# A change to a kernel

A Trainium2 kernel in raw Bass. Each change is traced through the code before it is run; then its result is given, and at the end why.

## The inputs

From the reference program:

~~~python
D_MODEL = 1024
BATCH = 1
SEQ = 256
DEPTH = 2
DEC_BATCH = 8
DEC_SEQ = 1
PAST_LEN = 1024
PAGE_SIZE = 128
HEAD_DIM = 128
ROPE_THETA = 500000.0
EPS = 1e-6
QBLK = 128
NEG = -1e30
N_EVEN = (DEPTH + 1) // 2
N_ODD = DEPTH // 2
A_HEADS = 4
A_QK_DIM = HEAD_DIM // 2
A_WIDTH = A_HEADS * HEAD_DIM
B_HEADS = 4
B_WIDTH = B_HEADS * HEAD_DIM
IDX_HEADS = 4
IDX_DIM = 64
IDX_TOPK = 256
C_HEADS = 4
C_WIDTH = C_HEADS * HEAD_DIM
CMP_BLK = 32
CMP_STRIDE = 16
CMP_HIDDEN = 256
SEL_BLK = 64
N_SEL = 16
C_WINDOW = 512
FORCE_BONUS = 1e4
D_PAIRS = ((128, 1), (512, 4), (2048, 16))
D_HEADS = 4
D_WIDTH = D_HEADS * HEAD_DIM
EVEN_SPLITS = (A_WIDTH, A_WIDTH, A_WIDTH, A_WIDTH, B_WIDTH, HEAD_DIM, HEAD_DIM, B_WIDTH, IDX_HEADS * IDX_DIM, IDX_DIM, IDX_HEADS)
E_EVEN = sum(EVEN_SPLITS)
ODD_SPLITS = (C_WIDTH, HEAD_DIM, HEAD_DIM, HEAD_DIM, HEAD_DIM, HEAD_DIM, HEAD_DIM, 3 * C_HEADS, C_WIDTH) + (D_WIDTH,) * (3 * len(D_PAIRS)) + (D_WIDTH,)
E_ODD = sum(ODD_SPLITS)
~~~

The reference program's inputs, by name, type and shape:

~~~text
x_prompt: float32 [1, 256, 1024]
x_sample: float32 [8, 1, 1024]
cache_a_k: float32 [1, 80, 128, 4, 2, 64]
cache_a_v: float32 [1, 80, 128, 4, 128]
cache_b_k: float32 [1, 80, 128, 128]
cache_b_v: float32 [1, 80, 128, 128]
cache_b_idx: float32 [1, 80, 128, 64]
cache_c_cmp_k: float32 [1, 80, 128, 128]
cache_c_cmp_v: float32 [1, 80, 128, 128]
cache_c_sel_k: float32 [1, 80, 128, 128]
cache_c_sel_v: float32 [1, 80, 128, 128]
state_c_win_k: float32 [1, 8, 512, 128]
state_c_win_v: float32 [1, 8, 512, 128]
state_d_k0: float32 [1, 8, 128, 4, 128]
state_d_v0: float32 [1, 8, 128, 4, 128]
state_d_k1: float32 [1, 8, 512, 4, 128]
state_d_v1: float32 [1, 8, 512, 4, 128]
state_d_k2: float32 [1, 8, 1024, 4, 128]
state_d_v2: float32 [1, 8, 1024, 4, 128]
page_table: int32 [8, 8]
pre_norm: float32 [2, 1024]
post_norm: float32 [2, 1024]
w_in_even: float32 [1, 1024, 3652]
w_out_even: float32 [1, 1024, 1024]
diff_lambda: float32 [1, 4, 64]
w_in_odd: float32 [1, 1024, 6924]
w_out_odd: float32 [1, 1024, 1024]
cmp_pos: float32 [1, 2, 32, 128]
cmp_w1: float32 [1, 2, 32, 128, 256]
cmp_w2: float32 [1, 2, 256, 128]
~~~

## The kernel

This version passes the check below. Parts that the changes do not touch are left out, as marked.

~~~python
import math
from contextlib import ExitStack
import numpy as np
import concourse.bass as bass
from concourse import mybir
F32 = mybir.dt.float32
I32 = mybir.dt.int32
ALU = mybir.AluOpType
ACT = mybir.ActivationFunctionType
AX = mybir.AxisListType
D = 1024
KT = D // 128
HD = 128
H = 4
NB = 8
L = 1024
PAGE = 128
ROWS = 8
SUB = PAGE // ROWS
# ... lines 20 to 24 left out
EVEN = dict(qa=0, ka=512, va=1024, ga=1536, qb=2048, kb=2560, vb=2688, gb=2816, qi=3328, ki=3584, wi=3648)
E_EVEN = 3652
ODD = dict(qc=0, kcr=512, vcr=640, ksel=768, vsel=896, kwin=1024, vwin=1152, gl=1280, gc=1292, gd=6412)
# ... lines 28 to 30 left out
PAIRS = ((128, 1), (512, 4), (2048, 16))
DW = tuple(min(w, L) for w, _ in PAIRS)
DN = tuple(w // d for w, (_, d) in zip(DW, PAIRS))
CB, CS, CH = 32, 16, 256
NC_S, NC_P = 63, 15
NSEL = 17
# ... lines 37 to 43 stand in the diff
SLOTS = 3
SLOT = 4096
# ... lines 46 to 56 left out
def constants():
    c = np.zeros((128, N_CONST), np.float32)
    def put(name, a):
        at, n = CONST[name]
        c[:a.shape[0], at:at + n] = a
# ... lines 62 to 79 left out
    put("e64", b[:, None] == np.arange(64)[None] // 8)
    put("e32", b[:, None] == np.arange(32)[None] // 4)
    r = np.arange(64)
    put("hm64", r[:, None] % 8 == b[None])
# ... lines 84 to 92 stand in the diff
    put("overlap", (cs < ss + 64) & (cs + CB > ss))
    j = np.arange(NSEL)
    put("bonus", np.broadcast_to(np.where((j == 0) | (j >= NSEL - 2), 1e4, 0.0), (8, NSEL)))
    put("sub", p[:, None] % SUB)
# ... lines 97 to 99 left out
        self.full, self.free, self.view, self.banks = full, free, view, banks
        self.made = self.read = 0
# ... lines 102 to 106 left out
    def arrive(self, k=1):
        at = self.read % self.banks
        self.read += k
        self.reading = self.view[:, at * 512:(at + k) * 512]
        return self.read
def ap(view, *dims, at=0):
    return bass.AP(view.tensor, view.offset + at, [list(view.ap[0])] + [list(d) for d in dims])
def build(nc, ins, outs):
    ctx = ExitStack()
    with ctx:
# ... lines 117 to 119 left out
        def sem(name):
            if name not in sems:
                sems[name] = ctx.enter_context(nc.semaphore(name))
            return sems[name]
        const = sb("const", [128, N_CONST])
        def C(name, rows=128):
            at, n = CONST[name]
            return const[0:rows, at:at + n]
# ... lines 128 to 132 left out
        X = sb("X", [128, 3, D])
        NW = sb("NW", [128, D])
        PD = sb("PD", [128, 2048])
# ... lines 136 to 143 left out
        SM = sb("SM", [128, 2, 768])
        HR = [SM[:, 0, 0:512], PD[:, 0:512]]
        HS = [SM[0:8, 0, 0:512], PD[0:8, 512:1024]]
        SA = sb("SA", [128, 512])
# ... lines 148 to 150 left out
        VC = sb("VC", [64, NB, HD])
# ... lines 152 to 160 left out
        small = sb("small", [64, 64])
        PN = sb("PN", [64, 3, 8])
        PNT = sb("PNT", [8, 3, 64])
# ... lines 164 to 168 left out
        T = Ring(sem("T_full"), sem("T_free"), psum[:, 0:1024], 2)
# ... lines 170 to 172 left out
        O = Ring(sem("O_full"), sem("O_free"), psum[:, 3072:4096], 2)
        items, place, released = [], {}, {}
        def item(name, queue, parts):
            place[name] = (len(items) % SLOTS, None)
            items.append((name, queue, parts))
# ... lines 178 to 182 left out
        def chunks(l):
            return [(c, min(512, width[l] - c)) for c in range(0, width[l], 512)]
        def weights(kind, l, w, cs):
            for c, n in cs:
                src = w[0].rearrange("(k p) n -> p k n", p=128)[:, :, c:c + n]
                item(f"{kind}{l}_{c}", "sp", [("w", src, n)])
        def gathered(name, cache, cols, per_slot):
            for s in range(0, NB, per_slot):
                item(f"{name}_{s // per_slot}", "pool",
                     [("gather", cache, b, (b - s) * ROWS * cols, ROWS * cols) for b in range(s, s + per_slot)])
        def w1(tag, kv, half):
# ... lines 194 to 199 stand in the diff
            weights("win", 0, w_in[0], [c])
            if i >= 2:
                gathered_one("ak", ins["cache_a_k"], i - 2)
        gathered_one("ak", ins["cache_a_k"], 6)
# ... lines 204 to 210 left out
        gathered("av", ins["cache_a_v"], 512, 1)
        gathered("bk", ins["cache_b_k"], HD, 4)
        gathered("bv", ins["cache_b_v"], HD, 4)
# ... lines 214 to 219 stand in the diff
                        w1("w1p", kv, half)
        gathered("ck", ins["cache_c_sel_k"], HD, 4)
# ... lines 222 to 231 stand in the diff
        for i, (n, queue, parts) in enumerate(items):
            s = f"slot_{'loaded' if queue == 'sp' else 'gathered'}{i % SLOTS}"
            arrived[s] = arrived.get(s, 0) + 16 * len(parts)
            arrival[n] = (sem(s), arrived[s])
        def slot_of(name):
            s = order[name] % SLOTS
            return ring[:, s * SLOT:(s + 1) * SLOT]
        level, seen, marks, latest = {}, {}, {}, [None, 0]
        def count(s, by=1):
            level[s.name] = level.get(s.name, 0) + by
            latest[:] = [s, level[s.name]]
            return level[s.name]
        def due(who, name, k=1):
            seen[who, name] = seen.get((who, name), 0) + k
            return seen[who, name]
        def mark(name, s, value):
            marks[name] = (s, value)
        def release(name, s, value):
            released[name] = (s, value)
# ... lines 251 to 338 left out
        def stream(eng, i, name, parts):
            wait_slot(eng, i)
            slot = ring[:, (i % SLOTS) * SLOT:(i % SLOTS + 1) * SLOT]
            arrived = arrival[name][0]
            for part in parts:
                if part[0] == "w":
                    _, src, n = part
                    eng.dma_start(ap(slot[:, 0:1], [n, KT], [1, n]), src).then_inc(arrived, 16)
                elif part[0] == "full":
                    _, src = part
                    a, b = src.shape[1:]
                    eng.dma_start(ap(slot[:, 0:1], [b, a], [1, b]), src).then_inc(arrived, 16)
                elif part[0] == "rows":
                    _, src, n = part
                    eng.dma_start(ap(slot[0:n, 0:1], [512, NB], [1, 512]), src).then_inc(arrived, 16)
                else:
                    _, cache, b, at, n = part
                    rows = bass.AP(cache.tensor, cache.offset, [[n, cache.shape[1] * SUB], [1, n]])
# ... lines 357 to 372 left out
        def state(l, name, c, n):
# ... lines 374 to 382 left out
            rows = o.shape[2]
# ... lines 384 to 388 left out
        for name, c in (("c_cmp_k", "kcr"), ("c_cmp_v", "vcr"), ("c_sel_k", "ksel"), ("c_sel_v", "vsel"),
                        ("c_win_k", "kwin"), ("c_win_v", "vwin")):
            state(1, name, ODD[c], 128)
        for g in range(3):
            state(1, f"d_k{g}", ODD[f"kd{g}"], 512)
# ... lines 394 to 400 stand in the diff
            for b in range(NB):
                m = kept * n // 16
                MOVES.append((bass.AP(dst.tensor, dst.offset + b * new * n, [[m, 16], [1, m]]),
                              bass.AP(src.tensor, src.offset + (b * old + old - kept) * n, [[m, 16], [1, m]])))
        block = ctx.enter_context(nc.Block())
        @block.tensor
        def _(pe):
            mm = nc.tensor.matmul
# ... lines 409 to 411 left out
            def folded(kv, tag, lhs, m, rs=range(CB)):
                pe.wait_ge(T.free, T.claim())
                out = T.filling
                for r in rs:
                    if r % 16 == 0:
                        pe.wait_ge(*arrival[f"{tag}{kv}_{r // 16}"])
# ... lines 418 to 429 left out
            def compress(kv):
                pe.wait_ge(P.free, P.claim(2))
                out = P.filling
                for r in range(CB):
                    if r % 16 == 0:
                        pe.wait_ge(*arrival[f"w1s{kv}_{r // 16}"])
# ... lines 436 to 605 left out
            def dec_scores(name, per_slot, tiles, w, masked):
# ... lines 607 to 616 left out
                for i in range(len(jobs) + 1):
                    if i < len(jobs):
                        b, half = jobs[i]
                        pe.wait_ge(*arrival[f"{name}_{b // per_slot}"])
                        slot = slot_of(f"{name}_{b // per_slot}")
# ... lines 622 to 646 left out
            def dec_new_T(rows, n):
                pe.wait_ge(T.free, T.claim())
                tp = T.filling
                for g in range(n):
                    last = tr(tp[0:8, g * rows:(g + 1) * rows], PN[0:rows, g, :])
                last.then_inc(T.full, 1)
            def spread(kind):
# ... lines 654 to 672 stand in the diff
                if new_query:
                    dec_query(z, q, HD, k, HD)
                else:
# ... lines 676 to 678 left out
                    pe.wait_ge(T.free, T.made)
# ... lines 680 to 690 left out
            def cache_rows(kv, halves=(0, 1)):
                for half in halves:
                    pe.wait_ge(*arrival[f"rows{kv}_{half}"])
                    slot = slot_of(f"rows{kv}_{half}")
# ... lines 695 to 703 left out
                pe.wait_ge(T.free, T.made)
            def broadcast_query(zs, q, b):
                pe.wait_ge(O.free, O.claim())
                out = O.filling
                mm(out[:, :], ap(C("one8", 8)[:, b:b + 1], [0, 128]), zs[0:8, q:q + 512],
                   start=True, stop=True).then_inc(O.full, 1)
            def decode(z, zs):
                dec_query(zs, ODD["qc"], HD, None, 0)
                pe.wait_ge(P.free, P.made)
# ... lines 713 to 723 left out
                mm(out[0:8, 0:NSEL], small[0:NC_S, 24:32], C("overlap", NC_S), start=True, stop=True)\
                    .then_inc(O.full, 1)
                pe.wait_ge(sem("dec_pd"), due("pe", "dec_pd"))
# ... lines 727 to 734 stand in the diff
                yield
                yield from dec_shared(zs, "c", 4, 8, None, ODD["ksel"], ODD["vsel"], True, False, 4)
                yield from dec_shared(zs, "w", 8, 4, None, ODD["kwin"], ODD["vwin"], False, False, 8)
                yield PAUSE
                pe.wait_ge(O.free, O.claim())
# ... lines 740 to 750 stand in the diff
                for g in range(3):
                    last = tr(out[0:32, g * 128:g * 128 + DN[g]], SA[0:DN[g], g * 32:(g + 1) * 32])
# ... lines 753 to 756 left out
                yield PAUSE
                pe.wait_ge(sem("dec_pd"), due("pe", "dec_pd"))
# ... lines 759 to 772 stand in the diff
                last.then_inc(O.full, 1)
                release("dv_2", O.full, O.made)
                yield PAUSE
                spread("d")
                pe.wait_ge(Q.free, Q.made)
# ... lines 778 to 784 left out
            for l in (0, 1):
                z, zs = zt[l], zt[l][2]
                if l == 0:
# ... lines 788 to 859 left out
                    dec_probs_T(64, [(r * 128, 128) for r in range(ROWS)])
                    dec_new_T(64, 1)
                    second(1, hid, 512, NB, NC_S)
# ... lines 863 to 878 stand in the diff
                    pe.wait_ge(sem("own_mask"), due("pe", "own_mask"))
                    mm(out[0:32, 0:1], C("e32", 8), small[0:8, 50:51], start=True, stop=True).then_inc(O.full, 1)
# ... lines 881 to 886 stand in the diff
                        pe.wait_ge(T.free, T.claim())
# ... lines 888 to 892 left out
                        pe.wait_ge(T.free, T.made)
# ... lines 894 to 910 left out
                pe.wait_ge(T.free, T.made)
# ... lines 912 to 915 left out
                if l == 0:
                    to_xT(1, "xn", lambda t, k: PD[:, k * 128:(k + 1) * 128], 2)
                    pe.wait_ge(T.free, T.made)
        @block.scalar
        def _(eng):
            act = nc.scalar.activation
            copy = nc.scalar.copy
# ... lines 923 to 1087 left out
            def dec_pd(tiles):
# ... lines 1089 to 1091 left out
                copy(ap(PD[:, 0:1], [256, tiles], [36, NB], [1, H]),
                     ap(tp[:, 0:1], [32, tiles], [4, NB], [1, H])).then_inc(T.free, 1)
                eng.wait_ge(T.free, count(T.free))
            def dec_new(rows, n, s):
                eng.wait_ge(T.full, T.arrive())
                tp = T.reading
                copy(PNT[:, 0:n, 0:rows], ap(tp[0:8, 0:1], [rows, n], [1, rows])).then_inc(T.free, 1)
                eng.wait_ge(T.free, count(T.free))
                eng.sem_inc(sem(s), 1)
                count(sem(s))
            def dec_shared(tiles, n, new_query):
                if new_query:
                    dec_query(HD, True)
                else:
                    eng.wait_ge(T.full, T.arrive())
                    tp = T.reading
                    copy(KN[:, :], tp[:, 0:8]).then_inc(T.free, 1)
# ... lines 1109 to 1118 left out
            def decode():
# ... lines 1120 to 1123 left out
                tp = T.reading
                eng.wait_ge(sem("pd_zero"), due("act", "pd_zero"))
# ... lines 1126 to 1132 stand in the diff
                eng.sem_inc(sem("dec_pd"), 1)
                count(sem("dec_pd"))
                yield PAUSE
                yield PAUSE
                yield
# ... lines 1138 to 1145 stand in the diff
                tp = T.reading
                eng.wait_ge(sem("pd_zero"), due("act", "pd_zero"))
                for g in range(3):
                    n = DN[g]
                    signal, by = (T.free, 1) if g == 2 else (sem("act_chain"), 1)
                    copy(ap(PD[0:n, g * 256:g * 256 + 1], [36, NB], [1, H]),
                         ap(tp[0:n, g * 32:g * 32 + 1], [4, NB], [1, H])).then_inc(signal, by)
# ... lines 1153 to 1168 left out
            copy(posT[:, :], tp[:, 0:64]).then_inc(T.free, 1)
# ... lines 1170 to 1177 left out
            for l in (0, 1):
                z, zs = zt[l], zt[l][2]
# ... lines 1180 to 1281 left out
        def _(eng):
            V = nc.vector
            tt, ts, stt = V.tensor_tensor, V.tensor_scalar, V.scalar_tensor_tensor
            mul, add, sub = ALU.mult, ALU.add, ALU.subtract
# ... lines 1286 to 1293 left out
                tt(ap(tmp, [w, heads], [half, 2], [1, half]), both, sin, mul).then_inc(sem("dve_chain"), 1)
                eng.wait_ge(sem("dve_chain"), count(sem("dve_chain")))
                tt(both, both, cos, mul).then_inc(sem("dve_chain"), 1)
                eng.wait_ge(sem("dve_chain"), count(sem("dve_chain")))
                tt(lo, lo, ap(RT[0:n, half:half + 1], [w, heads], [1, half]), sub).then_inc(sem("dve_chain"), 1)
                eng.wait_ge(sem("dve_chain"), count(sem("dve_chain")))
                tt(hi, hi, ap(RT[0:n, 0:1], [w, heads], [1, half]), add).then_inc(sem("dve_chain"), 1)
                eng.wait_ge(sem("dve_chain"), count(sem("dve_chain")))
# ... lines 1302 to 1304 left out
                    tt(y, x, x, mul).then_inc(sem("dve_chain"), 1)
                    eng.wait_ge(sem("dve_chain"), count(sem("dve_chain")))
                    ts(y, y, 0.044715, 1.0, mul, add).then_inc(sem("dve_chain"), 1)
                    eng.wait_ge(sem("dve_chain"), count(sem("dve_chain")))
                    tt(y, y, x, mul).then_inc(sem("dve_chain"), 1)
                    eng.wait_ge(sem("dve_chain"), count(sem("dve_chain")))
# ... lines 1311 to 1314 left out
                    ts(y, y, 1.0, 0.5, add, mul).then_inc(sem("dve_chain"), 1)
                    eng.wait_ge(sem("dve_chain"), count(sem("dve_chain")))
                    tt(x, x, y, mul).then_inc(sem("dve_chain"), 1)
                    eng.wait_ge(sem("dve_chain"), count(sem("dve_chain")))
# ... lines 1319 to 1327 left out
                V.reciprocal(r, x).then_inc(sem("dve_chain"), 1)
                eng.wait_ge(sem("dve_chain"), count(sem("dve_chain")))
                tt(x, r, r, mul).then_inc(sem("dve_chain"), 1)
                eng.wait_ge(sem("dve_chain"), count(sem("dve_chain")))
                tt(x, x, ms, mul).then_inc(sem("dve_chain"), 1)
                eng.wait_ge(sem("dve_chain"), count(sem("dve_chain")))
                ts(x, x, -0.5, 1.5, mul, add).then_inc(sem("dve_chain"), 1)
                eng.wait_ge(sem("dve_chain"), count(sem("dve_chain")))
                tt(r, r, x, mul).then_inc(sem("dve_chain"), 1)
                eng.wait_ge(sem("dve_chain"), count(sem("dve_chain")))
                return r
            def xn(l, t):
# ... lines 1340 to 1344 left out
                stt(PD[0:n, 0:1024], X[0:n, t, :], r, NWP[0:n, :], mul, mul).then_inc(sem("xn"), 1)
                eng.wait_ge(sem("xn"), count(sem("xn")))
            def gate(l, name):
                c = (EVEN if l == 0 else ODD)[name]
                for t, (_, n) in enumerate(TOK):
                    eng.sem_inc(sem("gate_next"), 1)
# ... lines 1351 to 1353 left out
                    ts(SM[0:n, 0, 0:512], SM[0:n, 0, 0:512], 1.0, 0.5, add, mul).then_inc(sem("dve_chain"), 1)
                    eng.wait_ge(sem("dve_chain"), count(sem("dve_chain")))
                    tt(g, g, SM[0:n, 0, 0:512], mul).then_inc(sem("dve_chain"), 1)
                    eng.wait_ge(sem("dve_chain"), count(sem("dve_chain")))
                    if name == "gc":
                        eng.wait_ge(sem("gl_tanh"), due("dve", "gl_tanh"))
                        g = zt[l][t][0:n, ODD["gl"]:ODD["gl"] + 12]
                        ts(g, g, 1.0, 0.5, add, mul).then_inc(sem("dve_chain"), 1)
                        eng.wait_ge(sem("dve_chain"), count(sem("dve_chain")))
# ... lines 1363 to 1366 left out
            def score_a(b):
                eng.wait_ge(*arrival[f"ak_{b}"])
                slot = slot_of(f"ak_{b}")
# ... lines 1370 to 1372 left out
                tt(kv3, kv3, ap(o[:, 0:1], [0, ROWS], [1, 512]), mul).then_inc(O.free, 1)
                eng.wait_ge(O.free, count(O.free))
                V.tensor_reduce(ap(SA[:, b * 8:b * 8 + 1], [64, ROWS], [1, 8]),
                                ap(slot[:, 0:1], [512, ROWS], [64, 8], [1, 64]), AX.X, add)\
# ... lines 1377 to 1382 stand in the diff
                if n >= 2:
# ... lines 1384 to 1392 left out
            def combine(u, n):
# ... lines 1394 to 1396 left out
                V.reciprocal(stat[:, 16:18], den).then_inc(sem("dve_chain"), 1)
                eng.wait_ge(sem("dve_chain"), count(sem("dve_chain")))
                ts(stat[:, 17:18], stat[:, 17:18], lam[:, 5:6], None, mul).then_inc(sem("dve_chain"), 1)
                eng.wait_ge(sem("dve_chain"), count(sem("dve_chain")))
                ts(x[:, nk:2 * nk], x[:, nk:2 * nk], stat[:, 17:18], None, mul).then_inc(sem("dve_chain"), 1)
                eng.wait_ge(sem("dve_chain"), count(sem("dve_chain")))
                stt(x[:, 0:nk], x[:, 0:nk], stat[:, 16:17], x[:, nk:2 * nk], mul, add).then_inc(sem("diffs"), 1)
# ... lines 1404 to 1416 left out
                V.reciprocal(r, den).then_inc(sem("dve_chain"), 1)
                eng.wait_ge(sem("dve_chain"), count(sem("dve_chain")))
# ... lines 1419 to 1421 left out
                        .then_inc(sem("dve_chain"), 1)
                    eng.wait_ge(sem("dve_chain"), count(sem("dve_chain")))
                if kind == "cmp":
                    ts(r, r, C("cmpok")[:, t:t + 1], None, mul).then_inc(sem("dve_chain"), 1)
                    eng.wait_ge(sem("dve_chain"), count(sem("dve_chain")))
# ... lines 1427 to 1437 left out
                    tt(acc, acc, RT[:, 0:128 * k], add).then_inc(sem("dve_chain"), 1)
                    eng.wait_ge(sem("dve_chain"), count(sem("dve_chain")))
# ... lines 1440 to 1442 left out
                    tt(g, g, RT[:, 0:128 * k], mul).then_inc(sem("dve_chain"), 1)
                    eng.wait_ge(sem("dve_chain"), count(sem("dve_chain")))
# ... lines 1445 to 1457 left out
                    V.max(w8, work).then_inc(sem("dve_chain"), 1)
                    eng.wait_ge(sem("dve_chain"), count(sem("dve_chain")))
                    V.match_replace(work, w8, work, -BIG).then_inc(sem("dve_chain"), 1)
                    eng.wait_ge(sem("dve_chain"), count(sem("dve_chain")))
# ... lines 1462 to 1465 left out
                V.tensor_tensor_reduce(out=small[0:32, 0:8], in0=o[0:32, 0:8], in1=C("bm32", 32), scale=1.0,
                                       scalar=0.0, op0=mul, op1=add, accum_out=dst)\
                    .then_inc(O.free, 1)
                eng.wait_ge(O.free, count(O.free))
            def dec_soft(rows, src, n, scale, own):
                k, o = own
                m = n - k
                if src is not None:
                    bank = S if l == 0 else Q
                    ts(SR[l][0:rows, 0:m], src, -scale, None, mul).then_inc(bank.free, 2)
                    eng.wait_ge(bank.free, count(bank.free, 2))
                if k:
                    ts(SR[l][0:rows, m:n], o, -scale, None, mul).then_inc(sem("dve_chain"), 1)
                    eng.wait_ge(sem("dve_chain"), count(sem("dve_chain")))
                V.tensor_reduce(stat[0:rows, 20:21], SR[l][0:rows, 0:n], AX.X, ALU.min).then_inc(sem("dec_scaled"), 1)
                eng.wait_ge(sem("dec_scaled"), count(sem("dec_scaled")))
                eng.wait_ge(sem("dec_exp"), due("dve", "dec_exp"))
                V.reciprocal(stat[0:rows, 22:23], stat[0:rows, 21:22]).then_inc(sem("dve_chain"), 1)
                eng.wait_ge(sem("dve_chain"), count(sem("dve_chain")))
            def dec_new(rows, cols, bm):
                for g, c in enumerate(cols):
                    ts(PN[0:rows, g, :], bm, SR[l][0:rows, c:c + 1], None, mul).then_inc(sem("dve_chain"), 1)
                    eng.wait_ge(sem("dve_chain"), count(sem("dve_chain")))
            def zero_pd():
                V.memset(PD[:, :], 0.0).then_inc(sem("pd_zero"), 1)
                eng.wait_ge(sem("pd_zero"), count(sem("pd_zero")))
# ... lines 1492 to 1500 stand in the diff
            def dec_finish(kind, z):
# ... lines 1502 to 1508 left out
                elif kind in ("cmp", "c", "w"):
# ... lines 1510 to 1516 left out
                    if kind != "cmp":
                        tt(acc, acc, dst, add).then_inc(sem("dve_chain"), 1)
                        eng.wait_ge(sem("dve_chain"), count(sem("dve_chain")))
# ... lines 1520 to 1523 left out
            def dec_shared(kind, z, tiles, masked):
                n = tiles * 128
                dec_own(HD, small[0:32, 8:9])
                if kind == "b":
                    tt(small[0:32, 8:9], small[0:32, 8:9], small[0:32, 51:52], add).then_inc(sem("dve_chain"), 1)
                    eng.wait_ge(sem("dve_chain"), count(sem("dve_chain")))
# ... lines 1530 to 1537 left out
                    .then_inc(sem("dve_chain"), 1)
                eng.wait_ge(sem("dve_chain"), count(sem("dve_chain")))
                dec_new(32, [n], C("bm32", 32))
                eng.sem_inc(sem("dec_probs"), 1)
# ... lines 1542 to 1549 left out
            def decode(zs):
# ... lines 1551 to 1553 left out
                ts(SR[l][0:32, 0:NC_S], SR[l][0:32, 0:NC_S], stat[0:32, 22:23], None, mul)\
                    .then_inc(sem("dec_probs"), 1)
                eng.wait_ge(sem("dec_probs"), count(sem("dec_probs")))
# ... lines 1557 to 1563 stand in the diff
                eng.wait_ge(O.full, O.arrive())
                o = O.reading
                imp = RT[0:8, 0:NSEL]
                tt(imp, o[0:8, 0:NSEL], C("bonus", 8), add).then_inc(O.free, 1)
                eng.wait_ge(O.free, count(O.free))
                fill(topk(imp, 16, stat[0:8, 32:40]))
                ts(imp, imp, -2e38, NEG, ALU.is_gt, mul).then_inc(sem("dve_chain"), 1)
                eng.wait_ge(sem("dve_chain"), count(sem("dve_chain")))
                V.tensor_copy(ap(SR[l][0:8, 0:1], [128, ROWS], [8, 16], [1, 8]),
                              ap(imp[:, 0:1], [0, ROWS], [1, 16], [0, 8]))\
                    .then_inc(sem("dve_chain"), 1)
                eng.wait_ge(sem("dve_chain"), count(sem("dve_chain")))
# ... lines 1576 to 1578 left out
                eng.sem_inc(sem("dec_mask"), 1)
# ... lines 1580 to 1583 left out
                for g in range(3):
                    q, k = ODD[f"qd{g}"], ODD[f"kd{g}"]
                    tt(HR[l][0:8], zs[0:8, q:q + 512], zs[0:8, k:k + 512], mul).then_inc(sem("dve_chain"), 1)
                    eng.wait_ge(sem("dve_chain"), count(sem("dve_chain")))
# ... lines 1588 to 1591 left out
                eng.sem_inc(sem("own_d"), 1)
# ... lines 1593 to 1596 left out
                tt(ap(small[0:32, 0:1], [4, 3], [1, H]), ap(o[0:32, 0:1], [4, 3], [1, H]),
                   ap(C("hm32", 32)[:, 0:1], [0, 3], [1, H]), mul).then_inc(O.free, 1)
                eng.wait_ge(O.free, count(O.free))
# ... lines 1600 to 1626 stand in the diff
                eng.wait_ge(sem("dve_chain"), count(sem("dve_chain")))
                for g in range(3):
# ... lines 1629 to 1636 left out
                eng.sem_inc(sem("dec_probs"), 1)
# ... lines 1638 to 1645 left out
            ts(index[:, :], ptab[:, :], float(SUB), C("sub"), mul, add).then_inc(sem("index"), 1)
# ... lines 1647 to 1653 left out
            V.memset(small[:, :], 0.0).then_inc(sem("dve_chain"), 1)
# ... lines 1655 to 1670 left out
            ts(lam[:, 5:6], lam[:, 4:5], LAM_INIT, -1.0, add, mul).then_inc(sem("dve_chain"), 1)
            eng.wait_ge(sem("dve_chain"), count(sem("dve_chain")))
            ts(coef[:, 0:1], C("mone", 64), lam[0:64, 5:6], None, mul).then_inc(sem("dve_chain"), 1)
            eng.wait_ge(sem("dve_chain"), count(sem("dve_chain")))
            tt(coef[:, 1:2], coef[:, 0:1], C("mzero", 64), add).then_inc(sem("dve_chain"), 1)
            eng.wait_ge(sem("dve_chain"), count(sem("dve_chain")))
            for l in (0, 1):
                z, zs = zt[l], zt[l][2]
                n_chunks = len(chunks(l))
                for i in range(n_chunks):
# ... lines 1681 to 1685 left out
                    if l == 0 and i == 1:
                        tt(RT[0:8, 0:256], zs[0:8, 0:256], zs[0:8, 512:768], mul).then_inc(sem("dve_chain"), 1)
# ... lines 1688 to 1691 left out
                        tt(RT[0:8, 0:256], zs[0:8, 256:512], zs[0:8, 768:1024], mul).then_inc(sem("dve_chain"), 1)
# ... lines 1693 to 1698 left out
                        V.tensor_tensor_reduce(out=small[0:64, 0:8], in0=o[0:64, 0:8], in1=C("hm64", 64), scale=1.0,
                                               scalar=0.0, op0=mul, op1=add, accum_out=small[0:64, 11:12])\
                            .then_inc(O.free, 1)
# ... lines 1702 to 1707 stand in the diff
                        for kv in range(2):
                            gelu(hx, x2, False)
# ... lines 1710 to 1718 left out
                        eng.sem_inc(sem("kcp_roped"), 1)
                        count(sem("kcp_roped"))
                eng.sem_inc(sem("roped"), 1)
                count(sem("roped"))
                mark(f"roped{l}", *latest)
                if l == 0:
# ... lines 1725 to 1731 left out
                    ts(small[0:32, 16:24], C("bm32", 32), small[0:32, 10:11], None, mul).then_inc(sem("dve_chain"), 1)
# ... lines 1733 to 1740 left out
                    ts(SR[l][0:32, 1024:1025], small[0:32, 9:10], 0.0, None, ALU.max).then_inc(sem("relu_rows"), 1)
                    eng.wait_ge(sem("relu_rows"), count(sem("relu_rows")))
                    eng.sem_inc(sem("scores_a"), 1)
# ... lines 1744 to 1870 left out
                for t in range(3):
                    eng.sem_inc(sem("mix"), 1)
                    count(sem("mix"))
                eng.sem_inc(sem("y_free"), 1)
                count(sem("y_free"))
                mark(f"mixed{l}", *latest)
                for t, (_, n) in enumerate(TOK):
# ... lines 1878 to 1881 left out
                    tt(X[0:n, t, :], X[0:n, t, :], Y[t][0:n], add).then_inc(sem("x_next"), 1)
# ... lines 1883 to 1887 left out
        def _(sp):
            small_in = sem("const_in")
            for out, src in SMALL:
                sp.dma_start(out, src, allow_slow_non_contiguous=True).then_inc(small_in, 16)
            def load_norm(dst, name, l, s):
                w = ins[name][l]
                sp.dma_start(dst, bass.AP(w.tensor, w.offset, [[0, 128], [1, D]])).then_inc(sem(s), 16)
# ... lines 1895 to 1897 left out
            for i, (name, queue, parts) in enumerate(items):
                if queue == "sp":
                    stream(sp, i, name, parts)
                if name == "wout0_512":
                    sp.wait_ge(*marks["mixed0"])
                    load_norm(NWP, "pre_norm", 1, "pre_in")
                if name == "win1_2048":
# ... lines 1905 to 1911 stand in the diff
            for t in range(2):
                sp.wait_ge(*marks[f"x_done1_{t}"])
                sp.dma_start(outs["y_prompt"][0, t * 128:(t + 1) * 128, :], X[:, t, :]).then_inc(sem("out1"), 16)
            sp.wait_ge(*marks["x_done1_2"])
            sp.dma_start(outs["y_sample"].rearrange("b o d -> b (o d)"), X[0:8, 2, :]).then_inc(sem("out1"), 16)
            sp.wait_ge(sem("out1"), 48)
            sp.wait_ge(sem("out0"), 16 * (len(OUTS0) + len(OUTS1)))
            sp.wait_ge(sem("moved"), 16 * len(MOVES))
        @block.gpsimd
        def _(pool):
            pool.wait_ge(sem("index"), 1)
            moves = list(MOVES)
# ... lines 1924 to 1932 stand in the diff
            for dst, src in moves:
                pool.dma_start(dst, src).then_inc(sem("moved"), 16)
# ... lines 1935 to 1958 left out
def kernel(**inputs):
# ... lines 1960 to 1962 left out
    arrays, ins, outs = {}, {}, {}
    for name in NAMES + ("const",):
        a = constants() if name == "const" else np.ascontiguousarray(inputs[name])
        arrays[f"in_{name}"] = a
        ins[name] = nc.dram_tensor(f"in_{name}", a.shape, mybir.dt.from_np(a.dtype), kind="ExternalInput").ap()
    shapes = out_shapes()
    for name, shape in shapes:
        outs[name] = nc.dram_tensor(f"out_{name}", shape, F32, kind="ExternalOutput").ap()
# ... lines 1971 to 1973 left out
~~~

## The check

Each version is built for the chip and then run in the instruction-level simulator with its race detector on. The run must end, and the outputs must be finite and agree with the reference within bounds. A version can fail by a data race, a semaphore race, a deadlock, NaN or inf, wrong values, a read of memory that it has not written, or a refusal by the build. The simulator fills memory that was never written with NaN and refuses most reads of bytes that still belong to an earlier tile.

## Change 1, to the kernel above

~~~diff
--- before.py
+++ after.py
@@ -37,7 +37,9 @@
 WIN = 512
 TOPK_P, TOPK_S = 64, 256
 CMP_AT = 4
+SCORE_D = {7: 0, 10: 1, 13: 2}
 STEPS = 3
+MOVES_EARLY = 22
 PAUSE, END = "pause", "end"
 LAM_INIT = 0.8 - 0.6 * math.exp(0.0)
 GELU_C = math.sqrt(2.0 / math.pi)
@@ -84,9 +86,8 @@
     put("bm64", r[:, None] // 8 == b[None])
     put("mzero", (r[:, None] % 2 == 0))
     put("mone", (r[:, None] % 2 == 1))
-    r = np.arange(32)
-    put("hm32", r[:, None] % 4 == np.arange(4)[None])
-    put("bm32", r[:, None] // 4 == b[None])
+    put("hm32", p[:, None] % 4 == np.arange(4)[None])
+    put("bm32", p[:, None] % 32 // 4 == b[None])
     put("one8", np.eye(8))
     put("fold", p[:, None] % 32 == np.arange(16)[None])
     cs, ss = np.arange(NC_S)[:, None] * CS, np.arange(NSEL)[None] * 64
@@ -194,6 +195,9 @@
             src = ins["cmp_w1"][0, kv, half * 16:half * 16 + 16].rearrange("r d h -> d r h")
             item(f"{tag}{kv}_{half}", "sp", [("full", src)])
         gathered("rows0", ins["cache_c_cmp_k"], HD, 4)
+        def d_rows(kv, g):
+            src = ins[f"state_d_{kv}{g}"][0].rearrange("b (n j) h e -> n j b (h e)", j=PAIRS[g][1])[:, 0]
+            item(f"d{kv}_{g}", "sp", [("rows", src, DN[g])])
         def gathered_one(name, cache, b):
             item(f"{name}_{b}", "pool", [("gather", cache, b, 0, ROWS * 512)])
         for i, c in enumerate(chunks(0)):
@@ -214,6 +218,8 @@
         weights("wout", 0, w_out[0], [(0, 512), (512, 512)])
         for i, c in enumerate(chunks(1)):
             weights("win", 1, w_in[1], [c])
+            if i in SCORE_D:
+                d_rows("k", SCORE_D[i])
             if i == CMP_AT:
                 for kv in range(2):
                     for half in range(2):
@@ -222,10 +228,8 @@
         gathered("cv", ins["cache_c_sel_v"], HD, 4)
         for n, w in (("wk", "state_c_win_k"), ("wv", "state_c_win_v")):
             item(n + "_0", "sp", [("full", ins[w][0].rearrange("b (p r) d -> p b (r d)", r=4))])
-        for kv in "kv":
-            for g, (_, d) in enumerate(PAIRS):
-                src = ins[f"state_d_{kv}{g}"][0].rearrange("b (n j) h e -> n j b (h e)", j=d)[:, 0]
-                item(f"d{kv}_{g}", "sp", [("rows", src, DN[g])])
+        for g in range(3):
+            d_rows("v", g)
         weights("wout", 1, w_out[1], [(0, 512), (512, 512)])
         order = {n: i for i, (n, _, _) in enumerate(items)}
         arrival, arrived = {}, {}
@@ -394,7 +398,7 @@
             state(1, f"d_v{g}", ODD[f"vd{g}"], 512)
         OUTS0, OUTS1 = OUTS[0], OUTS[1]
         MOVES = []
-        for name, n in [(f"d_{kv}{g}", 512) for g in range(3) for kv in "kv"] + [("c_win_k", 128), ("c_win_v", 128)]:
+        for name, n in [(f"d_{kv}{g}", 512) for g in (2, 1, 0) for kv in "kv"] + [("c_win_k", 128), ("c_win_v", 128)]:
             src, dst = ins["state_" + name], outs["s_" + name]
             old, new = src.shape[2], dst.shape[2]
             kept = new - 1
@@ -654,19 +658,21 @@
                 pe.wait_ge(sem("dec_head"), due("pe", "dec_head"))
                 pe.wait_ge(O.free, O.claim())
                 out = O.filling
-                mm(out[0:8, :], C("bm32", 32), HR[l][0:32], start=True, stop=True).then_inc(O.full, 1)
+                mm(out[0:8, :], C("bm32"), HR[l], start=True, stop=True).then_inc(O.full, 1)
             def dec_values(name, per_slot, tiles, z, v):
                 pe.wait_ge(sem("dec_pd"), due("pe", "dec_pd"))
                 pe.wait_ge(O.free, O.claim())
                 out = O.filling
+                mm(out[0:32, 0:HD], PNT[0:8, 0, 0:32], z[0:8, v:v + HD], start=True, stop=False)
                 for b in range(NB):
                     pe.wait_ge(*arrival[f"{name}_{b // per_slot}"])
                     slot = slot_of(f"{name}_{b // per_slot}")
                     for r in range(tiles):
                         c = ((b % per_slot) * tiles + r) * HD
-                        last = mm(out[0:32, 0:HD], PD[:, r * 256 + b * 32:r * 256 + b * 32 + 32],
-                                  slot[:, c:c + HD], start=b == 0 and r == 0, stop=False)
-                mm(out[0:32, 0:HD], PNT[0:8, 0, 0:32], z[0:8, v:v + HD], start=False, stop=True).then_inc(O.full, 1)
+                        g = 32 * (r % 4)
+                        last = mm(out[g:g + 32, 0:HD], PD[:, r * 256 + b * 32:r * 256 + b * 32 + 32],
+                                  slot[:, c:c + HD], start=b == 0 and 0 < r < 4, stop=b == NB - 1 and r >= tiles - 4)
+                last.then_inc(O.full, 1)
                 for s in range(NB // per_slot):
                     release(f"{name}_{s}", O.full, O.made)
             def dec_shared(z, name, per_slot, tiles, q, k, v, masked, new_query, vper):
@@ -727,8 +733,9 @@
                 pe.wait_ge(O.free, O.claim())
                 out = O.filling
                 for b in range(NB):
-                    last = mm(out[0:32, 0:HD], PD[0:NC_S, b * 32:b * 32 + 32], VC[0:NC_S, b, :],
-                              start=b == 0, stop=b == NB - 1)
+                    g = 32 * (b % 4)
+                    last = mm(out[g:g + 32, 0:HD], PD[0:NC_S, b * 32:b * 32 + 32], VC[0:NC_S, b, :],
+                              start=b < 4, stop=b >= NB - 4)
                 last.then_inc(O.full, 1)
                 yield PAUSE
                 spread("cmp")
@@ -740,11 +747,6 @@
                 out = O.filling
                 pe.wait_ge(sem("own_d"), due("pe", "own_d"))
                 mm(out[0:32, 0:12], C("e32", 8), small[0:8, 32:44], start=True, stop=True).then_inc(O.full, 1)
-                for g in range(3):
-                    for b in range(NB):
-                        broadcast_query(zs, ODD[f"qd{g}"], b)
-                        if b % 2:
-                            yield
                 pe.wait_ge(sem("scores_d"), due("pe", "scores_d"))
                 pe.wait_ge(Q.free, Q.claim(2))
                 out = Q.filling
@@ -759,14 +761,17 @@
                 pe.wait_ge(O.free, O.claim())
                 out = O.filling
                 for g in range(3):
+                    mm(out[32 * g:32 * g + 32, :], PNT[0:8, g, 0:32], zs[0:8, ODD[f"vd{g}"]:ODD[f"vd{g}"] + 512],
+                       start=True, stop=False)
+                for g in range(3):
                     pe.wait_ge(*arrival[f"dv_{g}"])
                     slot = slot_of(f"dv_{g}")
                     n = DN[g]
                     for b in range(NB):
-                        mm(out[0:32, :], PD[0:n, g * 256 + b * 32:g * 256 + b * 32 + 32],
-                           slot[0:n, b * 512:(b + 1) * 512], start=g == 0 and b == 0, stop=False)
-                    last = mm(out[0:32, :], PNT[0:8, g, 0:32], zs[0:8, ODD[f"vd{g}"]:ODD[f"vd{g}"] + 512],
-                              start=False, stop=g == 2)
+                        c = 32 * (b % 4)
+                        last = mm(out[c:c + 32, :], PD[0:n, g * 256 + b * 32:g * 256 + b * 32 + 32],
+                                  slot[0:n, b * 512:(b + 1) * 512], start=g == 0 and b == 3,
+                                  stop=g == 2 and b >= NB - 4)
                     if g < 2:
                         last.then_inc(sem("dv_used"), 1)
                         release(f"dv_{g}", sem("dv_used"), g + 1)
@@ -863,16 +868,20 @@
                     pe.wait_ge(sem("pd_pairs"), due("pe", "pd_pairs"))
                     pe.wait_ge(O.free, O.claim())
                     out = O.filling
+                    mm(out[0:32, :], PNT[0:8, 1, 0:32], zs[0:8, EVEN["va"]:EVEN["va"] + 512], start=True, stop=False)
                     for b in range(NB):
                         pe.wait_ge(*arrival[f"av_{b}"])
                         slot = slot_of(f"av_{b}")
                         for r in range(ROWS):
-                            last = mm(out[0:32, :], PD[:, r * 256 + b * 32:r * 256 + b * 32 + 32],
-                                      slot[:, r * 512:(r + 1) * 512], start=b == 0 and r == 0, stop=False)
-                        last.then_inc(sem("av_used"), 1)
-                        release(f"av_{b}", sem("av_used"), b + 1)
-                    mm(out[0:32, :], PNT[0:8, 1, 0:32], zs[0:8, EVEN["va"]:EVEN["va"] + 512],
-                       start=False, stop=True).then_inc(O.full, 1)
+                            g = 32 * (r % 4)
+                            last = mm(out[g:g + 32, :], PD[:, r * 256 + b * 32:r * 256 + b * 32 + 32],
+                                      slot[:, r * 512:(r + 1) * 512], start=b == 0 and 0 < r < 4,
+                                      stop=b == NB - 1 and r >= ROWS - 4)
+                        if b < NB - 1:
+                            last.then_inc(sem("av_used"), 1)
+                            release(f"av_{b}", sem("av_used"), b + 1)
+                    last.then_inc(O.full, 1)
+                    release(f"av_{NB - 1}", O.full, O.made)
                     spread("a")
                     pe.wait_ge(O.free, O.claim())
                     out = O.filling
@@ -881,6 +890,10 @@
                     fill(dec_shared(zs, "b", 4, 8, EVEN["qb"], EVEN["kb"], EVEN["vb"], True, True, 4))
                 else:
                     def between(i):
+                        if i in SCORE_D:
+                            pe.wait_ge(sem("qd_roped"), due("pe", "qd_roped"))
+                            for b in range(NB):
+                                broadcast_query(zs, ODD[f"qd{SCORE_D[i]}"], b)
                         if i != CMP_AT:
                             return
                         pe.wait_ge(P.free, P.made - 2)
@@ -1126,7 +1139,7 @@
                 copy(ap(PD[0:NC_S, 0:1], [36, NB], [1, H]), ap(tp[0:NC_S, 0:1], [4, NB], [1, H]))\
                     .then_inc(sem("act_chain"), 1)
                 eng.wait_ge(sem("act_chain"), count(sem("act_chain")))
-                copy(SA[0:NC_S, 0:32], tp[0:NC_S, 0:32]).then_inc(T.free, 1)
+                copy(SA[0:NC_S, 96:128], tp[0:NC_S, 0:32]).then_inc(T.free, 1)
                 eng.wait_ge(T.free, count(T.free))
                 eng.sem_inc(sem("imp_T"), 1)
                 count(sem("imp_T"))
@@ -1138,8 +1151,6 @@
                 yield from dec_shared(8, 1025, False)
                 yield from dec_shared(4, 513, False)
                 yield PAUSE
-                for _ in range(3 * NB // 2):
-                    yield
                 dec_exp(32, 387)
                 yield PAUSE
                 eng.wait_ge(T.full, T.arrive())
@@ -1377,6 +1388,25 @@
                     .then_inc(sem("dve_chain"), 1)
                 eng.wait_ge(sem("dve_chain"), count(sem("dve_chain")))
                 release(f"ak_{b}", *latest)
+            def score_d(g):
+                eng.sem_inc(sem("qd_roped"), 1)
+                count(sem("qd_roped"))
+                eng.wait_ge(*arrival[f"dk_{g}"])
+                slot = slot_of(f"dk_{g}")
+                n = DN[g]
+                for b in range(NB):
+                    eng.wait_ge(O.full, O.arrive())
+                    o = O.reading
+                    k = slot[0:n, b * 512:(b + 1) * 512]
+                    tt(k, k, o[0:n, :], mul).then_inc(O.free, 1)
+                    eng.wait_ge(O.free, count(O.free))
+                V.tensor_reduce(SA[0:n, g * 32:(g + 1) * 32], ap(slot[0:n, 0:1], [128, 32], [1, 128]), AX.X, add)\
+                    .then_inc(sem("dve_chain"), 1)
+                eng.wait_ge(sem("dve_chain"), count(sem("dve_chain")))
+                release(f"dk_{g}", *latest)
+                if g == 2:
+                    eng.sem_inc(sem("scores_d"), 1)
+                    count(sem("scores_d"))
             def soft(u, n):
                 eng.wait_ge(S.full, S.arrive(u["banks"]))
                 s = S.reading
@@ -1492,9 +1522,9 @@
             def head_rows(kind, wide):
                 eng.wait_ge(O.full, O.arrive())
                 o = O.reading
-                src = ap(o[0:32, 0:1], [128 if wide else 0, H], [1, 128])
-                hm = ap(C("hm32", 32)[:, 0:1], [1, H], [0, 128])
-                tt(ap(HR[l][0:32, 0:1], [128, H], [1, 128]), src, hm, mul).then_inc(O.free, 1)
+                src = ap(o[:, 0:1], [128 if wide else 0, H], [1, 128])
+                hm = ap(C("hm32")[:, 0:1], [1, H], [0, 128])
+                tt(ap(HR[l][:, 0:1], [128, H], [1, 128]), src, hm, mul).then_inc(O.free, 1)
                 eng.wait_ge(O.free, count(O.free))
                 eng.sem_inc(sem("dec_head"), 1)
                 count(sem("dec_head"))
@@ -1557,7 +1587,7 @@
                 zero_pd()
                 yield PAUSE
                 eng.wait_ge(sem("imp_T"), due("dve", "imp_T"))
-                V.tensor_reduce(small[0:NC_S, 24:32], ap(SA[0:NC_S, 0:1], [4, NB], [1, H]), AX.X, add)\
+                V.tensor_reduce(small[0:NC_S, 24:32], ap(SA[0:NC_S, 96:97], [4, NB], [1, H]), AX.X, add)\
                     .then_inc(sem("imp_in"), 1)
                 eng.wait_ge(sem("imp_in"), count(sem("imp_in")))
                 yield PAUSE
@@ -1600,27 +1630,6 @@
                 V.tensor_reduce(small[0:32, 12:15], ap(small[0:32, 0:1], [4, 3], [1, H]), AX.X, add)\
                     .then_inc(sem("dve_chain"), 1)
                 eng.wait_ge(sem("dve_chain"), count(sem("dve_chain")))
-                for g in range(3):
-                    eng.wait_ge(*arrival[f"dk_{g}"])
-                    slot = slot_of(f"dk_{g}")
-                    n = DN[g]
-                    for b in range(NB):
-                        eng.wait_ge(O.full, O.arrive())
-                        o = O.reading
-                        k = slot[0:n, b * 512:(b + 1) * 512]
-                        tt(k, k, o[0:n, :], mul).then_inc(O.free, 1)
-                        eng.wait_ge(O.free, count(O.free))
-                        if b == NB - 1:
-                            V.tensor_reduce(SA[0:n, g * 32:(g + 1) * 32],
-                                            ap(slot[0:n, 0:1], [128, 32], [1, 128]), AX.X, add)\
-                                .then_inc(sem("dve_chain"), 1)
-                            eng.wait_ge(sem("dve_chain"), count(sem("dve_chain")))
-                            release(f"dk_{g}", *latest)
-                            if g == 2:
-                                eng.sem_inc(sem("scores_d"), 1)
-                                count(sem("scores_d"))
-                        if b % 2:
-                            yield
                 eng.wait_ge(Q.full, Q.arrive(2))
                 s = Q.reading
                 V.memset(SR[l][0:32, 0:384], BIG).then_inc(sem("dve_chain"), 1)
@@ -1702,6 +1711,8 @@
                         eng.wait_ge(O.free, count(O.free))
                     if l == 0 and 1 <= i <= 6:
                         score_a(i - 1)
+                    if l == 1 and i + 1 in SCORE_D:
+                        score_d(SCORE_D[i + 1])
                     if l == 1 and i == CMP_AT - 1:
                         hx = [BM[:, 0:NC_P], BM[:, 16:16 + NC_P]]
                         x2 = [BM[:, 32:32 + NC_P], BM[:, 48:48 + NC_P]]
@@ -1905,7 +1916,7 @@
                     sp.wait_ge(*marks["x_done0_2"])
                     load_norm(NW[:, :], "post_norm", 1, "post_in")
                 for l, outs_l in ((0, OUTS0), (1, OUTS1)):
-                    if name == f"win{l}_{chunks(l)[-1][0]}":
+                    if name == (f"win0_{chunks(0)[-1][0]}" if l == 0 else "dk_2"):
                         sp.wait_ge(*marks[f"roped{l}"])
                         for out, src in outs_l:
                             sp.dma_start(out, src).then_inc(sem("out0"), 16)
@@ -1924,9 +1935,10 @@
             for i, (name, queue, parts) in enumerate(items):
                 if queue == "pool":
                     stream(pool, i, name, parts)
-                if i > order["idx_0"]:
+                early = name == "rows1_1"
+                if early or name.startswith("win1"):
                     wait_slot(pool, i)
-                    for _ in range(3 if name.startswith("win1") else 1):
+                    for _ in range(MOVES_EARLY if early else 3):
                         if moves:
                             dst, src = moves.pop(0)
                             pool.dma_start(dst, src).then_inc(sem("moved"), 16)
~~~

### Trace

1. Hunks in order.
 - New constants `SCORE_D`, `MOVES_EARLY`.
 - `hm32` and `bm32` grow from 32 to 128 rows.
 - `d_rows` is defined. The dk items move behind win1 chunks 7, 10 and 13. dv stays after wv.
 - `MOVES` runs over pairs 2, 1, 0.
 - `spread` contracts over 128 partitions. `dec_values`, cmp, d and a value products use four 32-partition groups of one O bank, with the PNT product first in all but cmp.
 - The query broadcasts leave PE `decode` and go to `between`.
 - ACT writes imp to SA columns 96:128 and loses 12 yields.
 - DVE gains `score_d` and loses its in-decode loop. `head_rows` covers 128 partitions.
 - SP issues OUTS1 at `dk_2`. Pool's moves are redistributed.

2. Constants. `p[:, None] % 32 // 4` parses as `(p%32)//4`, so partition 37 gives 1, equal to its group row 5. `put` uses `a.shape[0]`, now 128, and the column width is unchanged. Readers with `C("bm32", 32)` get the same rows 0:32. The removed `r = np.arange(32)` has no printed later reader. Closed.

3. Accumulation in `dec_values`, tiles=8. The PNT product writes out[0:32] with start. At b=0: r=0 has start False and adds in quadrant 0; r=1,2,3 have start True in quadrants 1,2,3; r=4 adds in quadrant 0. At b=3, r=5 adds in quadrant 1. At b=7, r=7 adds in quadrant 3. Does a start in quadrant 1 erase quadrant 0's bits in that bank? The Trainium skill's PSUM page says the zero region is the bank times the quadrants written, so it does not. With tiles=4 each quadrant is still opened. cmp starts b=0..3 in quadrants 0..3 and adds b=4..7.

4. d. Three PNT products open quadrants 0, 1, 2. Then g=0: b=0,1,2 add there, and b=3 has `start=g == 0 and b == 3`, opening quadrant 3. b=4..7 add, and so do g=1 and g=2 (K=64). a is like step 3 over 512 columns. All 128 partitions and all columns that `head_rows` reads are therefore written: 128 columns when not wide, 512 when wide. No NaN enters the K=128 product of `spread`.

5. Legality. Outputs begin at 0, 32, 64, 96 with M=32, the column-tile positions the Trainium skill's tensor-engine page lists. All products start at SBUF partition 0, so none is a second disjoint row tile in the same bank. Different column tiles may share a bank.

6. Is PNT ready when read first instead of last? ACT `dec_new` waits on its T.free copy and only then does `eng.sem_inc(sem(s), 1)`. PE waits `dec_pd` or `pd_pairs` before the group. Which name is passed for `s` is not printed. Between the old place and the new one PE met only arrivals of av, bv, cv, wv or dv, whose slots are not released by the PNT copy. So the old read already rested on the same wait. Closed on that.

7. HR over 128 partitions. HR[1] is PD[:, 0:512]. `head_rows` waits O.full, counted by the last value product, so PE has finished reading PD; matmuls complete in order. `zero_pd` clears all of PD for a next round. HR[0] is SM[:, 0, 0:512]; rows 32:128 are newly written. Printed SM users such as the gate work from row 0, thus overlap the old 0:32 range as well, and need an order with HR anyway. Remaining SM users are left out.

8. Releases. av_0..6 use `av_used` 1..7. av_7 uses `O.full, O.made`, taken right after `last.then_inc(O.full, 1)` and before the next claim, so the value names this group. No printed wait asks for av_used 8.

9. Item order. E_ODD is 6924, so 14 chunks, i=0..13. The tail is win10, dk_1, win11, win12, win13, dk_2, ck_0. With three slots dk_2 needs win11 released, ck_0 needs win12, and dk_0 needs win5. None waits on its own consumer. DVE scores at i=6, 9, 12.

10. Can DVE and PE wait on each other? DVE increments `qd_roped` at i=6, then waits dk_0 and O.full. PE in `between(7)` waits qd_roped 1, claims O eight times against DVE's O.free. The call site of `between` is left out, but the compression does the same thing: DVE at i=3 against `between(4)`. There w1p1_0 takes win4's slot, so `between(4)` must follow chunk 4's products while DVE is still at i=3; evacuating a later chunk evidently does not need DVE. i=12 against 13 has the same shape.

11. Are the queries there? D columns lie in 1804:6412, nine groups of 512; the qd offsets are not printed. Taking the latest place in each pair's triple: qd0 ends at 3340 (chunk 6), qd1 at 4876 (chunk 9), qd2 at 6412 (chunk 12). Even those equal the scoring points. Layer 0 likewise uses zs query and key columns inside the loop at i=1, so rotation per chunk is plausible; its lines are left out.

12. `score_d` itself. The slot holds 8×512=4096 floats for n=128,128,64 rows. Each tt is in place on its own 512 columns with one PSUM operand; each is waited through O.free before the reduce. `release(..., *latest)` follows the dve_chain count, so it names the reduce. `scores_d` is raised once and awaited once, before PE transposes SA.

13. SA lifetime. Scores sit in 0:96 from the win1 phase until d. imp now goes to 96:128 in ACT's write and DVE's read alike (`SA[0:NC_S, 96:97]`), so the old overwrite of columns 0:32 is avoided. Other layer 1 writers of SA, if any, are not printed.

14. Yields. PE lost 3×4=12, ACT `3 * NB // 2`=12, DVE 3×4=12. The PAUSEs around them are untouched, so the three generators stay level. O order: PE claims in `between` 7, 10, 13, and DVE arrives at 6, 9, 12, before decode on both.

15. SP. `stream` of dk_2 precedes the test on the name, so dk_2 is issued before SP waits for `roped1`; score_d(2), which precedes that mark, can end. Had the wait stayed at win1_6656 it would have blocked. Pool: 64 moves = 22 + 14×3, with a trailing loop for leftovers; `moved` still totals 16·64, and destinations are the same ones reordered. If rows1_1 sat elsewhere, the trailing loop still covers the moves.

16. Weighing. No fault was found in printed lines. The riskiest new access is `head_rows` reading `o[:, 0:1]` across 128 partitions, closed by the start of the PNT products together with the flags that open the remaining quadrants, `start=b == 0 and 0 < r < 4` and `g == 0 and b == 3`, and by `start=b < 4` for cmp. Residual doubt lies in unseen users of SA and SM and in the call site of `between`. The forecast is that the version will pass.

Verdict before the run: it passes the check (chance of passing: 82 in 100).

### Result

The version passed the check.

## Why change 1 passed

A near version deadlocked:

~~~text
DeadlockException: Deadlock detected!
simulate(): machine quiescent with 30 timeline(s) still parked — deadlock:
  Core 0: DVE waits for SP, SP waits for DVE.
  Core 0: DVE is stuck at I-5795 (EventSemaphore, just before kernel.py:1401): slot_loaded2 (Sem112) is 208 and must be >= 224. SP I-6444 (DMACopy, kernel.py:357) would add 16, but comes 34 instructions after I-6409, where SP is stuck; 2 more instructions would add to it.
  Core 0: SP is stuck at I-6409 (DMACopy, kernel.py:1922): roped (Sem120) is 1 and must be >= 2. DVE I-5841 (EventSemaphore, just before kernel.py:1419) would add 1, but comes 27 instructions after I-5795, where DVE is stuck.
[cut]
~~~

From that version to this one:

~~~diff
--- before.py
+++ after.py
@@ -1917,5 +1917,5 @@
                     load_norm(NW[:, :], "post_norm", 1, "post_in")
                 for l, outs_l in ((0, OUTS0), (1, OUTS1)):
-                    if name == f"win{l}_{chunks(l)[-1][0]}":
+                    if name == (f"win0_{chunks(0)[-1][0]}" if l == 0 else "dk_2"):
                         sp.wait_ge(*marks[f"roped{l}"])
                         for out, src in outs_l:
~~~

The place that could most easily break is SP's wait for `roped1`. `score_d(2)` runs inside DVE's layer 1 loop at i=12 (`i + 1 in SCORE_D`) and, after raising `qd_roped`, waits at `eng.wait_ge(*arrival[f"dk_{g}"])`. DVE raises `roped` for layer 1 only after that loop. The item dk_2 follows the last projection chunk, win1_6656, in SP's stream.

The near version tested for `win{l}_{chunks(l)[-1][0]}`. After issuing win1_6656, SP waited on `roped` before it issued dk_2. The message shows both halves. DVE is stuck at I-5795 with slot_loaded2 at 208 of 224, whose next increment is SP's I-6444. SP is stuck at I-6409 with `roped` at 1 of 2, whose increment is DVE's I-5841. Each awaited increment stands behind the other engine's wait; that DVE's is the dk_2 wait is a reading of the code.

In this version the test is `"dk_2"` for layer 1, and `stream(sp, i, name, parts)` stands before it. The load is issued before SP waits, `score_d(2)` can finish, and DVE reaches the `roped` increment.

The rule comes from the code and the message: an increment must not stand, on its engine, behind a wait that needs the other engine's blocked work.

The trace in hindsight. Step 15 decided it: dk_2 is issued before SP waits for `roped1`, and "Had the wait stayed at win1_6656 it would have blocked" is what the near run shows. Recounted: 14 chunks, last at 6656; 64 moves = 22 + 14×3; 12 yields removed from PE and ACT, and 12 from DVE.

Step 6 rests on left-out lines for the semaphore names and for which slots av takes. Step 10 infers the call site of `between` and says chunk evacuation "evidently does not need DVE". Steps 7, 11 and 13 leave SM users, qd offsets and SA writers open. The pass settles these doubts for the simulator run; a chip run was not run.

To carry over. When a consumer moves earlier and its load is placed behind a queue's existing wait, check whether the increment that wait needs comes after the consumer on its own engine; if so, that order deadlocks, and issuing the load before the wait, as here, cures it.
